# A change to a kernel

A Trainium2 kernel in Tile. Each change is traced through the code before it is run; then its result is given, and at the end why.

## The inputs

From the reference program:

~~~python
D_MODEL = 1024
BATCH = 1
SEQ = 128
DEPTH = 2
DEC_BATCH = 1
DEC_SEQ = 512
PAST_LEN = 128
GRID_W = 64
MIX_HALF = D_MODEL // 2
H_RET = 4
DV_RET = MIX_HALF // H_RET
DK_RET = DV_RET // 2
RET_CHUNK = 128
H_DIFF = 4
DV_DIFF = MIX_HALF // H_DIFF
DH_DIFF = DV_DIFF // 2
Q_BLOCK = 128
H_SWA = 8
KV_SWA = 2
SWA_GROUP = H_SWA // KV_SWA
DH_SWA = MIX_HALF // H_SWA
WINDOW = 128
SWA_BLOCK = 128
H_GLA = 4
DV_GLA = MIX_HALF // H_GLA
DK_GLA = DV_GLA // 2
GLA_RANK = 16
GLA_TAU = 16.0
GLA_CHUNK = 16
D_FF = 4 * D_MODEL
ROPE_BASE = 10000.0
N_EVEN = (DEPTH + 1) // 2
N_ODD = DEPTH // 2
ALPHA = (2 * DEPTH) ** 0.25
BETA = (8 * DEPTH) ** -0.25
EVEN_SPLITS = (H_RET * DK_RET, H_RET * DK_RET, H_RET * DV_RET, H_RET * DV_RET,
               H_DIFF * 2 * DH_DIFF, H_DIFF * 2 * DH_DIFF, H_DIFF * DV_DIFF)
ODD_SPLITS = (H_SWA * DH_SWA, KV_SWA * DH_SWA, KV_SWA * DH_SWA, H_GLA * DK_GLA, H_GLA * DK_GLA,
              H_GLA * DV_GLA, H_GLA * DV_GLA, 2 * GLA_RANK)
~~~

The reference program's inputs, by name, type and shape:

~~~text
x_prompt: float32 [1, 128, 1024]
x_sample: float32 [1, 512, 1024]
c: float32 [1, 1024]
state_ret: float32 [1, 1, 2, 4, 64, 128]
cache_diff_k: float32 [1, 1, 4, 2, 128, 64]
cache_diff_v: float32 [1, 1, 4, 128, 128]
cache_swa_k: float32 [1, 1, 2, 128, 64]
cache_swa_v: float32 [1, 1, 2, 128, 64]
state_gla: float32 [1, 1, 2, 4, 64, 128]
c_ctx: float32 [1024]
w_mod: float32 [2, 1024, 6144]
b_mod: float32 [2, 6144]
ln_g: float32 [2, 2, 1024]
ln_b: float32 [2, 2, 1024]
w_in_even: float32 [1, 1024, 3072]
w_out_even: float32 [1, 1024, 1024]
ret_decay: float32 [1, 2, 4]
diff_lam: float32 [1, 4, 64]
w_in_odd: float32 [1, 1024, 2336]
w_out_odd: float32 [1, 1024, 1024]
swa_sink: float32 [1, 8]
gla_w2: float32 [1, 2, 16, 256]
gla_b: float32 [1, 2, 256]
w_ff1: float32 [2, 1024, 4096]
w_ff2: float32 [2, 4096, 1024]
~~~

## The kernel

This version passes the check below. Parts that the changes do not touch are left out, as marked.

~~~python
from contextlib import ExitStack
import numpy as np
import concourse.bass as bass
import concourse.tile as tile
from concourse import mybir
from concourse._compat import with_exitstack
F32 = mybir.dt.float32
F32R = mybir.dt.float32r
I32 = mybir.dt.int32
AF = mybir.ActivationFunctionType
ALU = mybir.AluOpType
AX = mybir.AxisListType
PSUM = bass.MemoryType.PSUM
DRAM = bass.MemoryType.DRAM
P = 128
NT = 5
TOK = NT * P
D = 1024
KT = 8
HN = 320
ALPHA = 4.0 ** 0.25
LAM_INIT = 0.2
EPS = 1e-5
QS = 0.125
SLOT = 648
UW = 1024
NEG = -1e30
# ... lines 28 to 37 stand in the diff
NSMALL = 6
C_ID = 0
C_RC = C_ID + 128
C_RS = C_RC + 256
C_SW = C_RS + 256
C_KP = C_SW + 256
C_ALL = C_KP + 2
R_DF, R_DB, R_MF, R_MB, R_ALL = 0, 128, 256, 384, 512
V_C = 0
V_CC = 8
V_G = 16
V_B = 48
# ... lines 50 to 52 left out
def _consts():
    c = np.zeros((P, C_ALL), np.float32)
    i = np.arange(P)
    c[:, C_ID:C_ID + 128] = np.eye(P, dtype=np.float32)
# ... lines 57 to 64 left out
    c[:, C_RC:C_RC + 256] = rc.reshape(P, 256)
# ... lines 66 to 87 left out
class Order:
    def __init__(self, background):
        self.now = self.t = 0.0
        self.chains = []
        self.banks = [0.0, 0.0]
# ... lines 93 to 95 left out
    def take(self):
        i = self.accs.index(min(self.accs))
        if self.accs[i] < 1e30:
            self.now = max(self.now, self.accs[i])
# ... lines 100 to 102 left out
    def product(self, time):
        self.now += time
        self.t = max(self.t, self.now + 0.15)
    def busy(self, engine, time):
        spans = [x for x in self.spans.get(engine, []) if x[1] > self.now]
# ... lines 108 to 114 left out
    def spawn(self, gen, after=None):
        self.chains.append([gen, self.t if after is None else self.now + after, None, False])
# ... lines 117 to 152 left out
    def idle(self):
        later = [x for x in [c[1] for c in self.chains] + self.banks if self.now < x < 1e29]
        self.now = min(later) if later else self.now + 1.0
    def gemm(self, step, cond=None):
        while self.run_ready() or (cond is not None and not cond()):
            if not any(self.ready(c) for c in self.chains) and cond is not None and not cond():
                self.idle()
        self.t = self.now
        self.background()
        self.t = self.now
        step()
        self.give()
# ... lines 165 to 170 left out
        self.engine, self.name, self.order, self.fixed, self.rates = engine, name, order, fixed, rates
# ... lines 172 to 178 left out
class Group:
    def __init__(self, order, width):
        self.order, self.width, self.active, self.todo = order, width, 0, []
    def add(self, gens):
        self.todo += gens
        self.fill()
    def fill(self):
        while self.todo and self.active < self.width:
            self.active += 1
            self.order.spawn(self.wrap(self.todo.pop(0)))
    def wrap(self, gen):
        yield from gen
# ... lines 191 to 193 left out
def trunk_kernel(ctx: ExitStack, tc: tile.TileContext, io: dict, layers: int = 2, stop: str = ""):
    nc = tc.nc
    ctx.enter_context(tc.manual_schedule(engines={mybir.EngineType.PE}))
    const = ctx.enter_context(tc.tile_pool(name="const", bufs=1))
    hpool = ctx.enter_context(tc.tile_pool(name="hpool", bufs=4))
    gpool = ctx.enter_context(tc.tile_pool(name="gpool", bufs=NSLOT))
    mraw = ctx.enter_context(tc.tile_pool(name="mraw", bufs=MRAW))
    wraw = ctx.enter_context(tc.tile_pool(name="wraw", bufs=NRAW))
    wspl = ctx.enter_context(tc.tile_pool(name="wspl", bufs=NSPL))
    small = ctx.enter_context(tc.tile_pool(name="small", bufs=NSMALL))
    dram = ctx.enter_context(tc.tile_pool(name="dram", bufs=1, space=DRAM))
    ps_acc = ctx.enter_context(tc.tile_pool(name="ps_acc", bufs=4, space=PSUM))
    ps_s = ctx.enter_context(tc.tile_pool(name="ps_s", bufs=2, space=PSUM))
    uid = [0]
    def nm(s):
        uid[0] += 1
        return f"{s}_{uid[0]}"
    def slot(s):
        return gpool.tile([P, SLOT], F32, tag="g", name=nm(s))
    def sm(s, shape):
        return small.tile(shape, F32, tag="s" + "x".join(map(str, shape[1:])), name=nm(s))
    def acc(s):
        order.take()
        return ps_acc.tile([P, 512], F32, tag="acc", name=nm(s))
    def pss(s):
        return ps_s.tile([P, 1024], F32, tag="s", name=nm(s))
    load = nc.sync.dma_start
    def pin(i):
        if PIN and mod_hold[0]:
            tc.keep_in_program_order(i)
    order = Order(lambda: background())
# ... lines 225 to 227 left out
    def mm(o, a, b, **kw):
        nc.tensor.matmul(o, a, b, **kw)
        n = int(np.prod(b.shape[1:]))
        if a.dtype == F32R:
            c = n if n >= 256 else 4 * n
        else:
            c = max(n, 64) * 4 / max(1, P // int(np.prod(a.shape[1:])))
        order.product(c / 2400.0)
    def transpose(o, a):
        nc.tensor.transpose(o, a, ident)
        order.product(0.107)
    vec_tt = dve.tensor_tensor
    stt = dve.scalar_tensor_tensor
    def tcol(t):
        return slice(P * t, P * t + P)
    cst = const.tile([P, C_ALL], F32, name="cst")
# ... lines 244 to 249 stand in the diff
    dve.memset(ones, 1.0)
    cs = const.tile([P, KT, 32], F32, name="cs")
    dve.memset(cs, 0.0)
    th = const.tile([P, 16], F32, name="th")
    act.activation(th, vec[:, V_C:V_C + 16], AF.Tanh, scale=0.5)
    dve.tensor_scalar(th, th, 1.0, 0.5, op0=ALU.add, op1=ALU.mult)
    for r in range(2):
        vec_tt(cs[:, :, r], th[:, 8 * r:8 * r + 8], vec[:, 8 * r:8 * r + 8], op=ALU.mult)
    class Unit:
        def __init__(self, src, kt, n):
            self.src, self.kt, self.n = src, kt, n
        def load(self):
            tot = self.kt * self.n
            self.raw = wraw.tile([P, UW], F32, tag="wraw", name=nm("wraw"))
            load(self.raw[:, :tot], self.src)
            self.there = order.now + LOAD
        def split(self):
            tot = self.kt * self.n
            raw, self.raw = self.raw, None
            hi = wspl.tile([P, UW], F32R, tag="whi", name=nm("whi"))
            lo = wspl.tile([P, UW], F32R, tag="wlo", name=nm("wlo"))
            pin(act.copy(hi[:, :tot], raw[:, :tot]))
            pin(vec_tt(lo[:, :tot], raw[:, :tot], hi[:, :tot].bitcast(F32), op=ALU.subtract))
            self.time = order.t
            self.hi = hi[:, :tot].rearrange("p (k n) -> p k n", k=self.kt)
            self.lo = lo[:, :tot].rearrange("p (k n) -> p k n", k=self.kt)
    class Piece:
# ... lines 277 to 279 left out
        def hi(self, k, s=slice(None)):
            u, j = self.where[k]
            return u.hi[:, j, s]
# ... lines 283 to 286 left out
    class ModChunk:
        def __init__(self, l, c):
            self.l, self.c, self.raw = l, c, {}
        def load(self, k):
            self.raw[k] = mraw.tile([P, 512], F32, tag="mraw", name=nm("wmod"))
            load(self.raw[k], io["w_mod"][self.l, self.c, k])
        def step(self, k):
            raw = self.raw.pop(k)
            if k == KT - 2:
                self.b = slot("brow")
                load(self.b[0:64, :512], io["b_mod"][self.l, 512 * self.c:512 * self.c + 512].partition_broadcast(64))
            if k == 0:
                self.A = [slot("moda"), slot("moda")]
            a0, a1 = (a[:, :512] for a in self.A)
            if k == 0:
                act.activation(a0, raw, AF.Copy, scale=cs[:, k, 0:1])
                pool.tensor_scalar(a1, raw, cs[:, k, 1:2], 0.0, op0=ALU.mult, op1=ALU.add)
            else:
                if self.l == 0 and k % 8 not in MIX:
                    tmp = slot("modp")[:, :512]
                    act.activation(tmp, raw, AF.Copy, scale=cs[:, k, 0:1])
                    pool.tensor_tensor(a0, a0, tmp, op=ALU.add)
                else:
                    stt(a0, raw, cs[:, k, 0:1], a0, op0=ALU.mult, op1=ALU.add)
                pool.tensor_scalar(raw, raw, cs[:, k, 1:2], 0.0, op0=ALU.mult, op1=ALU.add)
                pool.tensor_tensor(a1, a1, raw, op=ALU.add)
            if k == KT - 1:
                order.spawn(self.finish(), order.t - order.now + FIN)
        def finish(self):
            l, a = self.l, self.c % 2
            kind = self.c // 2
            if a == 0:
                mods[l, kind] = dram.tile([2, 2, 512], F32, name=nm("mrow"))
            ps = acc("modps")
            b = self.b
            for r in range(2):
                mm(ps[32 * r:32 * r + 32, :], ones[:, 0:32], self.A[r][:, :512], start=True, stop=True)
            dve.tensor_tensor(b[0:64, :512], ps[0:64, :], b[0:64, :512], op=ALU.add)
            for r in range(2):
                load(mods[l, kind][r:r + 1, a, :], b[32 * r:32 * r + 1, :512])
# ... lines 327 to 333 left out
    done = set()
# ... lines 335 to 375 left out
    def load_unit():
        units[pos[2]].load()
        pos[2] += 1
    def split_unit():
        if pos[0] == pos[2]:
            load_unit()
        units[pos[0]].split()
        pos[0] += 1
# ... lines 384 to 396 left out
        for _ in range(2):
# ... lines 398 to 407 left out
    def use(key, oldest=None):
# ... lines 409 to 413 left out
    class FT:
# ... lines 415 to 417 left out
        def hi(self, k, c):
# ... lines 419 to 430 left out
    def gemm_tok(ps, hi, lo, w, n, ks, t, o=0):
# ... lines 432 to 437 left out
    def gemm_feat(o, ft, w, f0, c):
        fs = slice(f0, f0 + 128)
        for k in range(KT):
            mm(o, w.hi(k, fs), ft.hi(k, c), start=(k == 0), stop=False)
            mm(o, w.hi(k, fs), ft.lo(k, c), start=False, stop=False)
            mm(o, w.lo(k, fs), ft.hi(k, c), start=False, stop=(k == KT - 1))
# ... lines 444 to 448 left out
    def project(key, ft, post, n=256, cond=None):
        for t in range(NT):
            def step():
                w = use(key)
                ps = acc("proj")
                gemm_tok(ps, ft.hi, ft.lo, w, n, range(KT), t)
                post(t, ps)
            order.gemm(step, cond and (lambda: cond(t)))
    def project_feat(key, ft, post):
        for f in range(2):
            for half in range(2):
                def step():
                    w = use(key)
# ... lines 462 to 464 left out
                order.gemm(step)
    def later(f, after=None):
        def gen():
            f()
            yield 0.0
        order.spawn(gen(), after)
    def rsqrt(v, shape, iters=3):
        y = sm("rsq", shape)
        a = sm("rsqa", shape)
        dve.tensor_scalar(y.bitcast(I32), v.bitcast(I32), 1, None, op0=ALU.logical_shift_right)
        dve.tensor_scalar(y.bitcast(I32), y.bitcast(I32), -1.0, float(0x5F3759DF), op0=ALU.mult, op1=ALU.add)
        for _ in range(iters):
            vec_tt(a, y, y, op=ALU.mult)
            stt(a, a, -0.5, v, op0=ALU.mult, op1=ALU.mult)
            stt(y, a, 1.5, y, op0=ALU.add, op1=ALU.mult)
        return y
    X = {}
    def bc_row(dst, src):
        load(dst, src.partition_broadcast(P))
    def gate_rows(l, i):
        rows = []
        for r in range(2):
            rows.append([])
            for a in range(2):
                t = slot("gate")
                bc_row(t[:, :512], mods[l, 2 + 3 * i][r, a, :])
                rows[r].append(t)
        return rows
    def ln_rows(l, i):
        rows = []
        for src in (io["ln_g"], io["ln_b"]):
            rows.append([])
            for a in range(2):
                t = slot("lnrow")
                bc_row(t[:, :512], src[l, i, 512 * a:512 * a + 512])
                rows[-1].append(t)
        return rows
    def norm_cols(l, i):
# ... lines 503 to 506 left out
        A = const.tile([P, 8, 2], F32, name=nm("A"))
        B = const.tile([P, 8, 2], F32, name=nm("B"))
        dve.tensor_scalar(A, sc, 1.0, None, op0=ALU.add)
        vec_tt(B, A, bcol, op=ALU.mult)
        vec_tt(B, B, sh, op=ALU.add)
        vec_tt(A, A, gcol, op=ALU.mult)
        return A, B
    def gated(t, a, ps, rows, first, c=slice(0, 512)):
        g = rows[1 if t == 0 else 0][a][:, c]
        tmp = slot("tmp")[:, c]
        x = X[t][a][:, c]
        vec_tt(tmp, ps, g, op=ALU.mult)
        if first:
# ... lines 520 to 548 stand in the diff
            for a, c0, c1 in ((0, 0, 256), (0, 256, 512), (1, 0, 512)) if t == NT - 1 else ((0, 0, 512), (1, 0, 512)):
                c, far = slice(c0, c1), 512 * a + c1 <= cut
                x, g, b = X[t][a][:, c], rows[0][a][:, c], rows[1][a][:, c]
                if far:
                    act.activation(x, x, AF.Identity, scale=r, bias=nmr)
                    pool.tensor_tensor(x, x, g, op=ALU.mult)
                    pool.tensor_tensor(x, x, b, op=ALU.add)
                else:
                    stt(x, x, mv[:, 0:1], g, op0=ALU.subtract, op1=ALU.mult)
# ... lines 558 to 567 stand in the diff
        for k in range(KT):
            transpose(tp[:, tcol(k)], xn[k // 4][:, tcol(k % 4)])
        r_ = 1 if t == 0 else 0
        for a in range(2):
            h = slot("h32")
            for b in range(4):
                k = 4 * a + b
                act.activation(h[:, tcol(b)], tp[:, tcol(k)], AF.Identity,
                                     scale=A[:, k, r_:r_ + 1], bias=B[:, k, r_:r_ + 1])
# ... lines 577 to 591 stand in the diff
    def load_x(h):
        xt = [slot("xT") for _ in range(4)]
        for k in range(4):
            load(xt[k][:, :TOK], io["xT"][4 * h + k])
        return xt
    def mod_row(ps):
        row = slot("mrow")
        act.copy(row[:, :256], ps[:, :256])
        return row
    def mod_cols(h, row):
        tp = acc("modT")
        for e in range(2):
            transpose(tp[:, tcol(e)], row[:, tcol(e)])
        for s in range(2):
            o = V_BM + 8 * s + 4 * h
            vec_tt(first_mod[:, s, 4 * h:4 * h + 4, :].rearrange("p (b e) r -> p e b r", e=2),
                   tp[:, :256].rearrange("p (e s b r) -> p e s b r", e=2, s=2, b=2)[:, :, s, :, 0:2],
                   vec[:, o:o + 4].rearrange("p (b e) -> p e b", e=2).unsqueeze(3).broadcast_to([P, 2, 2, 2]), op=ALU.add)
        dve.tensor_scalar(sc1[:, 4 * h:4 * h + 4, :], first_mod[:, 1, 4 * h:4 * h + 4, :], 1.0, None, op0=ALU.add)
    def modulated(h, xt):
        for t in range(NT):
            r_ = 1 if t == 0 else 0
# ... lines 614 to 621 stand in the diff
            vec_tt(ft.l[h][:, :, tcol(t)], h4, hi.bitcast(F32), op=ALU.subtract)
    early = [pss("early"), pss("early"), acc("early")]
    def early_bank(t):
        return early[t // 2][:, 512 * (t % 2):512 * (t % 2) + 512]
    def early_part(t, h):
        for n in range(2):
            w, o, c = pieces[0, EVEN[n]], early_bank(t)[:, 256 * n:256 * n + 256], tcol(t)
            for k in range(4 * h, 4 * h + 4):
# ... lines 630 to 661 stand in the diff
        w = maps * 64
        C = cst[:, C_RC + 64 * (t - 1):C_RC + 64 * t].unsqueeze(1).broadcast_to([P, maps, 64])
        S = cst[:, C_RS + 64 * (t - 1):C_RS + 64 * t].rearrange("p (r h f) -> p r h f", r=2, h=2)
        a = slot("ropea")
        vec_tt(a[:, :w].rearrange("p (m d) -> p m d", m=maps), ps.rearrange("p (m d) -> p m d", m=maps), C, op=ALU.mult)
        b = a[:, w:2 * w].rearrange("p (m r h f) -> p m r h f", m=maps, r=2, h=2)
        v = ps.rearrange("p (m r h f) -> p m r h f", m=maps, r=2, h=2)
        for h in range(2):
            vec_tt(b[:, :, :, h, :], v[:, :, :, 1 - h, :],
                   S[:, :, h, :].unsqueeze(1).broadcast_to([P, maps, 2, 16]), op=ALU.mult)
        return a
    def transposed(s, src, n=NT):
        parts = []
        for c0, c1 in ((0, min(4, n)), (4, n)):
            if c1 > c0:
# ... lines 677 to 679 left out
                parts.append((slice(128 * c0, 128 * c1), tp[:, :128 * (c1 - c0)]))
        return parts
    def head_norm(o_list, gate_list, mulc, rs0=None):
        n = len(o_list) * NT
        mv = sm("hmv", [P, n, 2])
        for a, o in enumerate(o_list):
            for t in range(NT):
                st = sm("hbn", [P, 6])
                dve.bn_stats(st, o[:, tcol(t)])
                dve.bn_aggr(mv[:, a * NT + t, :], st)
        ve = sm("hve", [P, n])
        if rs0 is not None:
            s2 = sm("hs2", [P, n])
            vec_tt(s2, rs0, rs0, op=ALU.mult)
            vec_tt(ve, mv[:, :, 1], s2, op=ALU.mult)
            dve.tensor_scalar(ve, ve, EPS, None, op0=ALU.add)
        else:
            dve.tensor_scalar(ve, mv[:, :, 1], EPS, None, op0=ALU.add)
        r = rsqrt(ve, [P, n])
        if rs0 is not None:
            vec_tt(r, r, rs0, op=ALU.mult)
        if mulc != 1.0:
            dve.tensor_scalar(r, r, mulc, None, op0=ALU.mult)
        nmr = sm("nmr", [P, n])
        stt(nmr, mv[:, :, 0], -1.0, r, op0=ALU.mult, op1=ALU.mult)
        for a, o in enumerate(o_list):
            for t in range(NT):
                j = a * NT + t
                act.activation(o[:, tcol(t)], o[:, tcol(t)], AF.Identity, scale=r[:, j:j + 1], bias=nmr[:, j:j + 1])
            if gate_list is not None:
                pool.tensor_tensor(o[:, :TOK], o[:, :TOK], gate_list[a][:, :TOK], op=ALU.mult)
    def gate_project(key, ft, L):
        def post(t, ps):
# ... lines 713 to 715 left out
            act.activation(th_[:, :256], ps[:, :256], AF.Tanh, scale=0.5)
            for b in range(2):
                stt(L.sg[b][:, tcol(t)], th_[:, tcol(b)], 1.0, ps[:, tcol(b)], op0=ALU.add, op1=ALU.mult)
        project(key, ft, post)
        def ready():
            L.gated = True
        later(ready)
    def value_post(vs, out=None):
        def post(t, ps):
            if not vs:
                vs.extend([slot("v"), slot("v")])
            for b in range(2):
                act.copy(vs[b][:, tcol(t)], ps[:, tcol(b)])
                if out is not None and t == 0:
                    load(out[b], vs[b][:, 0:128])
        return post
    def value_project(key, ft, vs, out=None):
        project(key, ft, value_post(vs, out))
    class Linear:
        def __init__(self, q, s_in, s_out):
            self.q, self.s_in, self.s_out = q, s_in, s_out
            self.vs, self.gated, self.free, self.done = [], False, False, False
        def start(self):
            q = self.q
            S = self.S = [slot("Sf"), slot("Sb")]
            for d in range(2):
                c = 0 if d == 0 else 3
                load(S[d][:, tcol(c)], self.s_in[d, 2 * q:2 * q + 2].rearrange("h k e -> (h k) e"))
        def states(self, kws, decay):
            q, S = self.q, self.S
            for d in range(2):
                tiles = (1, 2, 3, 0) if d == 0 else (4, 3, 2, 0)
                u = acc("U")
                for i, t in enumerate(tiles):
                    for b in range(2):
                        mm(u[64 * b:64 * b + 64, tcol(i)], kws[d][:, 128 * t + 64 * b:128 * t + 64 * b + 64],
                           self.vs[b][:, tcol(t)], start=True, stop=True)
                for i, t in enumerate(tiles[:3]):
                    c = t - 1
                    n = c + 1 if d == 0 else c - 1
                    stt(S[d][:, tcol(n)], S[d][:, tcol(c)], decay(d, t), u[:, tcol(i)], op0=ALU.mult, op1=ALU.add)
                so = slot("so")
                act.copy(so[:, :128], u[:, tcol(3)])
                load(self.s_out[d, 2 * q:2 * q + 2].rearrange("h k e -> (h k) e"), so[:, :128])
        def outputs(self, b, qd, ST):
# ... lines 761 to 765 left out
            for t in range(1, NT):
                oc = po[:, tcol(t - 1)]
                mm(oc, ST[b][:, tcol(t)], vs[b][:, tcol(t)], start=True, stop=False)
                for d in range(2):
                    mm(oc, qd[d][pr, tcol(t)], S[d][pr, tcol(t - 1)], start=False, stop=(d == 1))
            act.copy(self.o[b][:, 128:640], po)
            p0 = acc("po0")
            mm(p0[:, :128], ST[b][:, 0:128], vs[b][:, 0:128], start=True, stop=True)
            act.copy(self.o[b][:, 0:128], p0[:, :128])
        def tail(self, cat, k):
            yield lambda: self.gated
            yield
            head_norm(self.o, self.sg, 0.5)
            yield
            for b in range(2):
                cat.put(k + b, transposed("catT", self.o[b]))
                yield
            yield
            self.done = True
    def v3(e):
        return e[:, :TOK].rearrange("p (t c) -> p t c", t=NT)
    def bc3(e):
        return e.unsqueeze(1).broadcast_to([P, NT, 128])
    def even_mixer(ft, cat, out_half):
        dls = slot("dl")
        dl = dls[:, :256]
        bc_row(dl, io["diff_lam"])
        pr = dls[:, 256:384].rearrange("p (a d) -> p a d", a=2)
        d4 = dl.rearrange("p (a b d) -> p a b d", a=2, b=2)
        vec_tt(pr, d4[:, :, 0, :], d4[:, :, 1, :], op=ALU.mult)
        ls = const.tile([P, 2], F32, name="ls")
        dve.reduce_sum(ls, pr, axis=AX.X)
        act.activation(ls, ls, AF.Exp)
        nlam = const.tile([P, 1], F32, name="nlam")
        vec_tt(nlam, ls[:, 1:2], ls[:, 0:1], op=ALU.subtract)
        dve.tensor_scalar(nlam, nlam, -LAM_INIT, None, op0=ALU.add)
        dec = const.tile([P, 2, 2], F32, name="dec")
        QW = slot("QW")
        KW = const.tile([P, 2, 4], F32, name="KW")
        DM = slot("DM")
        def decays():
            rd = const.tile([P, 8], F32, name="rd")
            bc_row(rd, io["ret_decay"])
            rc, rc2 = slot("rdec"), slot("rdec2")
            load(rc[:, :R_ALL], io["rdec"])
            load(rc2[:, :256], io["rdec2"])
            act.activation(rd, rd, AF.Exp)
            dve.tensor_scalar(rd, rd, -1.0, None, op0=ALU.mult)
            rdv = rd.rearrange("p (d q b) -> p d q b", d=2, q=2)
            lgc = const.tile([P, 2, 2], F32, name="lgc")
            for b in range(2):
                dve.tensor_copy(lgc[64 * b:64 * b + 64, :, :], rdv[64 * b:64 * b + 64, :, :, b])
            act.activation(dec, lgc, AF.Exp, scale=128.0)
            for q in range(2):
                for d in range(2):
                    act.activation(QW[:, tcol(2 * q + d)], rc2[:, tcol(d)], AF.Exp, scale=lgc[:, d, q:q + 1])
            for d in range(2):
                act.activation(KW[:, d, :], rd[:, 4 * d:4 * d + 4], AF.Exp, scale=cst[:, C_KP + d:C_KP + d + 1])
            dve.tensor_scalar(KW, KW, QS, None, op0=ALU.mult)
            DB = slot("DB")
            for h in range(4):
                act.activation(DM[:, tcol(h)], rc[:, R_DF:R_DF + 128], AF.Exp, scale=rd[:, h:h + 1])
                act.activation(DB[:, tcol(h)], rc[:, R_DB:R_DB + 128], AF.Exp, scale=rd[:, 4 + h:5 + h])
# ... lines 829 to 832 left out
        R = [Linear(q, io["state_ret"], io["o_ret"]) for q in range(2)]
# ... lines 834 to 839 left out
        def ret_chain(q):
# ... lines 841 to 844 left out
            for c, tp in transposed("kwT", kT):
                n = tp.shape[-1] // 128
                for d in range(2):
                    vec_tt(L.kw[d][:, c].rearrange("p (t b e) -> p t b e", b=2, e=64),
# ... lines 849 to 851 left out
            for b in range(2):
                yield "s"
                s = pss("rs")
                p_ = slice(64 * b, 64 * b + 64)
                for t in range(NT):
                    mm(s[:, tcol(t)], kT[p_, tcol(t)], qT[p_, tcol(t)], start=True, stop=True)
                vec_tt(v3(L.ST[b]), v3(s), bc3(DM[:, tcol(2 * q + b)]), op=ALU.mult)
            L.qd = [slot("qf"), slot("qb")]
            for d in range(2):
                vec_tt(v3(L.qd[d]), v3(qT), bc3(QW[:, tcol(2 * q + d)]), op=ALU.mult)
            yield
            L.states(L.kw, lambda d, t: dec[:, d, q:q + 1])
            yield
            L.outputs(0, L.qd, L.ST)
            L.outputs(1, L.qd, L.ST)
            yield from L.tail(cat, 2 * q)
        V = {}
        H = [dict(left=NT) for _ in range(4)]
        def qk_post(h):
            st = H[h]
            st["qT"], st["kT"], st["ck"] = slot("qT"), slot("kT"), slot("ck")
            load(st["ck"][:, 0:128], io["ckT"][h])
            load(st["ck"][:, 128:256], io["cache_diff_v"][h])
            def post(t, ps):
                qk = slot("qk")
                if t == 0:
                    act.copy(qk[:, :256], ps[:, :256])
                    for m in range(2):
                        load(io["o_dk"][h, m], qk[:, 128 + 64 * m:192 + 64 * m])
                else:
                    a = rope(ps[:, :256], t, 4)
                    vec_tt(qk[:, :256], a[:, :256], a[:, 256:512], op=ALU.add)
# ... lines 884 to 889 left out
                later(turn)
# ... lines 891 to 893 left out
        def value_args(h):
            V[h] = []
            return V[h], [io["o_dv"][h], io["o_dv"][h + 1]]
# ... lines 897 to 899 left out
        def diff_unit(h, t):
            st = H[h]
            if "o" not in st:
                st["o"] = slot("od")
                st["sums"] = const.tile([P, NT, 2], F32, name=nm("sums"))
# ... lines 905 to 910 left out
            for m in range(2):
                yield "s"
                pr_ = slice(64 * m, 64 * m + 64)
                s = pss("sd")
                if t == 0:
                    mm(s[:, 0:128], qT[pr_, tcol(0)], kT[pr_, 0:128], start=True, stop=True)
                else:
                    mm(s[:, 0:512], qT[pr_, tcol(t)], kT[pr_, 128:640], start=True, stop=True)
                    mm(s[:, 512:640], qT[pr_, tcol(t)], ck[pr_, 0:128], start=True, stop=True)
                mx = sm("mx", [P, 1])
                dve.reduce_max(mx, s[:, :nk], axis=AX.X)
                dve.tensor_scalar(mx, mx, -QS, None, op0=ALU.mult)
                p = slot("p")
                act.activation(p[:, :nk], s[:, :nk], AF.Exp, scale=QS, bias=mx,
                                     accum_out=sums[:, t, m:m + 1])
                pm.append(p)
                order.hold = order.t
            cr = sm("cr", [P, 1])
            dve.reciprocal(cr, sums[:, t, 1:2])
            stt(cr, cr, nlam, sums[:, t, 0:1], op0=ALU.mult, op1=ALU.mult)
            stt(pm[0][:, :nk], pm[1][:, :nk], cr, pm[0][:, :nk], op0=ALU.mult, op1=ALU.add)
            yield
            wT = slot("wTs")
            parts = transposed("wT", pm[0], nk // 128)
            if t > 0:
                (_, A), (_, B) = parts
                act.copy(wT[:, 0:256], A[:, 0:256])
                dve.tensor_copy(wT[:, 256:512], A[:, 256:512])
                act.copy(wT[:, 512:640], B)
            else:
                act.copy(wT[:, 0:128], parts[0][1])
            yield
            po = acc("odp")
            for b in range(nk // 128):
                vv = v[:, 0:128] if t == 0 else (v[:, tcol(b + 1)] if b < 4 else cv)
                mm(po[:, :128], wT[:, tcol(b)], vv, start=(b == 0), stop=(b == nk // 128 - 1))
            act.copy(o[:, tcol(t)], po[:, :128])
            st["left"] -= 1
            if st["left"] == 0:
                order.spawn(diff_tail(h))
        def diff_tail(h):
            st = H[h]
            rs0 = sm("rs0", [P, NT])
            dve.reciprocal(rs0, st["sums"][:, :, 0])
            head_norm([st["o"]], None, 1.0 - LAM_INIT, rs0)
            yield
            cat.put(4 + h, transposed("catT", st["o"]))
            yield
            st["done"] = True
# ... lines 960 to 975 stand in the diff
        later(lambda: diff(0), 2.0)
        qk(1)
        later(lambda: diff(1), 3.5)
        values(2)
        qk(2)
        later(lambda: diff(2), 3.5)
        rqk(0)
        qk(3)
        later(lambda: diff(3), 3.5)
        value_project((0, "RV0"), ft, R[0].vs)
        order.spawn(ret_chain(0))
        rqk(1)
        value_project((0, "RV1"), ft, R[1].vs)
        gate_project((0, "RG0"), ft, R[0])
        order.spawn(ret_chain(1))
        gate_project((0, "RG1"), ft, R[1])
        out_half(0, lambda: all("done" in st for st in H))
        return lambda: R[0].done and R[1].done
    def odd_mixer(ft, cat, out_half):
        ns = const.tile([P, 8], F32, name="nsink")
        sk = const.tile([P, 8], F32, name="sink")
        bc_row(sk, io["swa_sink"])
        dve.tensor_scalar(ns, sk, -1.0, None, op0=ALU.mult)
        w2 = slot("w2")[0:32, :512].rearrange("p (d c) -> p d c", d=2)
        dve.memset(w2, 0.0)
        for d in range(2):
            load(w2[16 * d:16 * d + 16, d, :], io["gla_w2"][d])
        skT = [slot("skT"), slot("skT")]
        sv = slot("sv")
        glT = slot("glT")
        ckv = slot("ckv")
        for m in range(2):
            load(ckv[:, tcol(m)], io["cskT"][m])
        load(ckv[:, 256:384], io["csv"])
        def skv_post(t, ps):
            kk = slot("kk")
            k4 = kk[:, :256].rearrange("p (m u d) -> p m u d", m=2, u=2)
            if t == 0:
                for u in range(2):
                    act.copy(k4[:, :, u, :], ps[:, :128].rearrange("p (m d) -> p m d", m=2))
                for m in range(2):
                    load(io["o_sk"][m], k4[:, m, 0, :])
# ... lines 1018 to 1024 left out
            if t == 0:
                for m in range(2):
                    load(io["o_sv"][m], sv[:, 64 * m:64 * m + 64])
# ... lines 1028 to 1035 left out
            later(turn)
        G = [Linear(q, io["state_gla"], io["o_gla"]) for q in range(2)]
        def gqk(q):
            L = G[q]
            L.qk = [slot("gqT"), slot("gkT")]
            def post(f, c, ps):
                act.activation(L.qk[f][:, c], ps, AF.Copy, scale=(QS if f == 0 else 1.0))
            project_feat((1, f"GQK{q}"), ft, post)
        def gates(q):
            L = G[q]
            es, ms = [], []
            for d in range(2):
                bcol = vec[:, V_GB + 2 * d + q:V_GB + 2 * d + q + 1]
                e, mn = slot("ge"), slot("gm")
                for half in range(2):
                    c = slice(HN * half, HN * half + HN)
                    s = acc("z")
                    mm(s[:, :HN], w2[:, d, 128 * q:128 * q + 128], glT[0:32, c], start=True, stop=True)
                    act.activation(e[:, c], s[:, :HN], AF.Abs, bias=bcol)
                    dve.tensor_scalar(mn[:, c], s[:, :HN], bcol, 0.0, op0=ALU.add, op1=ALU.min)
                es.append(e)
                ms.append(mn)
            for d in range(2):
                act.activation(es[d][:, :TOK], es[d][:, :TOK], AF.Exp, scale=-1.0)
            for d in range(2):
                act.activation(es[d][:, :TOK], es[d][:, :TOK], AF.Ln, bias=1.0)
            L.A = []
            for d in range(2):
                ev = es[d][:, :TOK]
                vec_tt(ev, ms[d][:, :TOK], ev, op=ALU.subtract)
                A = slot("gA")
                A3 = A[:, :NT * 129].rearrange("p (t c) -> p t c", t=NT)
                pool.memset(A3[:, :, 0:1], 0.0)
                for t in range(NT):
                    dve.tensor_tensor_scan(A3[:, t, 1:129], ones, ev[:, tcol(t)], 0.0, op0=ALU.mult, op1=ALU.add)
                L.A.append(A3)
        def gla_chain(q):
            L = G[q]
            def diag(b):
# ... lines 1075 to 1079 left out
                for t in range(NT):
# ... lines 1081 to 1167 left out
        def sq(m):
# ... lines 1169 to 1310 left out
    def out_projection(l, cat, env, h, t, a):
        ks = OUT_TILES[l][4 * h:4 * h + 4]
        cut = h == 1 and t == NT - 1 and a == 1
        for n in range(2):
# ... lines 1315 to 1318 left out
            if cut:
                c = slice(256 * n, 256 * n + 256)
                gated(t, a, ps[:, c], env["rows"], False, c)
        if not cut:
            gated(t, a, ps, env["rows"], h == 0)
    def squared(src, hi, lo, r):
        act.activation(r, src, AF.Relu)
        act.activation(hi, r, AF.Square)
        vec_tt(r, r, r, op=ALU.mult)
        vec_tt(lo, r, hi.bitcast(F32), op=ALU.subtract)
    def layer(l, ft, xd):
        last_layer = l + 1 == layers
        cat = Cat()
        env = {}
        done.discard("half")
        def out_half(h, cond):
            order.drain(cond)
            need_mods(l, (2,))
            env["rows"] = gate_rows(l, 0)
            for a in range(2):
                for t in range(NT):
                    def step():
                        if a == 0:
                            X[t] = [None, None]
                        X[t][a] = slot("x")
                        src = io["x"][t * P:(t + 1) * P, 512 * a:512 * a + 512] if l == 0 else xd[t][a]
                        load(X[t][a][:, :512], src)
                        out_projection(l, cat, env, 0, t, a)
                    order.gemm(step)
        cond = (even_mixer if l == 0 else odd_mixer)(ft, cat, out_half)
        ln = ln_rows(l, 0)
        need_mods(l, (3, 4))
        mod_hold[0] = True
        A, B = norm_cols(l, 0)
        ft = FT("h")
        for t in range(NT):
            for a in range(2):
                order.gemm(lambda: out_projection(l, cat, env, 1, t, a), cond)
            order.spawn(norm(t, ln, ft, A, B, False, ("m", l, t)))
        del cat, env
        rows = None
        for g in range(8):
            last = g == 7
            parts = [(slot("ghi")[:, :TOK].bitcast(F32R), slot("glo")[:, :TOK].bitcast(F32R)) for _ in range(4)]
            if g == 0:
                mod_hold[0] = False
                for c, last_t in ((slice(0, 256), 1), (slice(256, TOK), NT - 1)):
                    for f in range(4):
# ... lines 1367 to 1371 left out
                        order.gemm(step, lambda: all(("m", l, t) in done for t in range(last_t + 1)))
                need_mods(l, (5,))
                mod_left[1] = 0
                rows = gate_rows(l, 1)
            else:
                for f in range(4):
                    sp = pss("ff") if f < 2 else None
                    for half in range(2):
# ... lines 1380 to 1385 left out
                        order.gemm(step)
                    if f < 2:
                        squared(two(sp), *[two2(x) for x in (*parts[f], slot("relu2")[:, :TOK])])
            def mlp_block(t, nh):
                w = use((l, "2", g, nh), (l, "2", g, 0) if last else None)
                c = tcol(t)
                for n in (slice(0, 256), slice(256, 512)) if last and t == NT - 1 and nh else (slice(0, 512),):
                    ps = acc("fps")[:, n]
                    for f in range(4):
                        hv, lv = parts[f]
                        mm(ps, hv[:, c], w.hi(f, n), start=(f == 0), stop=False)
                        mm(ps, hv[:, c], w.lo(f, n), start=False, stop=False)
                        mm(ps, lv[:, c], w.hi(f, n), start=False, stop=(f == 3))
                    gated(t, nh, ps, rows, g == 0, n)
# ... lines 1400 to 1406 stand in the diff
                if not last_layer:
                    need_mods(l + 1, (0, 1))
# ... lines 1409 to 1428 stand in the diff
        ft, xd = layer(l, ft, xd)
_OUTS = [("y", (640, 1024)), ("o_ret", (2, 4, 64, 128)), ("o_dk", (4, 2, 128, 64)), ("o_dv", (4, 128, 128)),
         ("o_sk", (2, 128, 64)), ("o_sv", (2, 128, 64)), ("o_gla", (2, 4, 64, 128))]
def _pieces(w, groups):
    out = []
    for cols in groups:
        a = np.concatenate([w[:, s:e] for s, e in cols], axis=1)
        out.append(a.reshape(8, 128, -1).transpose(1, 0, 2).reshape(128, -1))
    return out
def _units(w):
    return np.moveaxis(w.reshape(*w.shape[:-1], 2, UW), -2, -3)
def _layout(i):
# ... lines 1441 to 1446 left out
    a["consts"], a["rdec"], a["rdec2"], a["gmask"] = _consts()
# ... lines 1448 to 1453 left out
    a["w_mod0"] = wm[0, :, :2048].reshape(8, 128, 2, 2, 2, 256).transpose(3, 0, 1, 2, 4, 5).reshape(2, 8, 128, 1024)
# ... lines 1455 to 1496 left out
    sk = np.asarray(i["cache_swa_k"])[0, 0].transpose(0, 2, 1)
    a["cskT"] = np.concatenate([sk, sk], axis=1)
    a["csv"] = np.asarray(i["cache_swa_v"])[0, 0].transpose(1, 0, 2).reshape(128, 128)
    return {k: np.ascontiguousarray(v, dtype=np.float32) for k, v in a.items()}
def kernel(**inputs):
# ... lines 1502 to 1507 left out
    io = {}
    for name, a in arrays.items():
        io[name] = nc.dram_tensor(f"in_{name}", a.shape, _mybir.dt.from_np(a.dtype), kind="ExternalInput").ap()
    for name, shape in _OUTS:
        io[name] = nc.dram_tensor(f"out_{name}", shape, F32, kind="ExternalOutput").ap()
# ... lines 1513 to 1519 left out
~~~

## The check

Each version is built for the chip and then run in the instruction-level simulator with its race detector on. The run must end, and the outputs must be finite and agree with the reference within bounds. A version can fail by a data race, a semaphore race, a deadlock, NaN or inf, wrong values, a read of memory that it has not written, or a refusal by the build. The simulator fills memory that was never written with NaN and refuses most reads of bytes that still belong to an earlier tile. Tile gives a tile its slot at its first write; tiles of one tag take their slots in the order in which the code first writes them, while other ready work may be reordered; a deadlock over slots is found when the kernel is built.

## Change 1, to the kernel above

~~~diff
--- before.py
+++ after.py
@@ -28,10 +28,15 @@
 NSLOT = 39
 NRAW = 3
 PIN = False
-EARLY = (2, 5)
+EARLY = (0, 2, 5, 8, 8)
+START = 40.0
 LOAD = 4.0
 NSPL = 5
 MOD_SPACE = (4.0, 3.6)
+XN_POOL = 2
+LO_POOL = 0
+UPD = 12.0
+DRS = False
 FIN = 4.0
 MIX = ()
 MRAW = 3
@@ -244,6 +249,7 @@
     vec = const.tile([P, V_ALL], F32, name="vec")
     load(vec, io["vecs"])
     ident = cst[:, C_ID:C_ID + 128]
+    load(ident, io["consts"][:, C_ID:C_ID + 128])
     eps_t = const.tile([P, 1], F32, name="eps_t")
     dve.memset(eps_t, EPS)
     ones = const.tile([P, 128], F32, name="ones")
@@ -520,29 +526,37 @@
             stt(x, x, ALPHA, tmp, op0=ALU.mult, op1=ALU.add)
         else:
             vec_tt(x, x, tmp, op=ALU.add)
-    def norm(t, rows, ft, A, B, final, key):
+    def norm(t, rows, ft, A, B, final, key, xd=None):
         cuts = [(0, 0, 512), (1, 0, 512)] if t < NT - 1 else [(0, 0, 256), (0, 256, 512), (1, 0, 256), (1, 256, 512)]
         st = sm("bn", [P, 4, 6])[:, :len(cuts), :]
         mv = sm("mv", [P, 2])
         for i, (a, c0, c1) in enumerate(cuts):
             dve.bn_stats(st[:, i, :], X[t][a][:, c0:c1])
         dve.bn_aggr(mv, st)
-        ve = sm("ve", [P, 1])
-        sq = sm("sq", [P, 1])
-        act.activation(sq, mv[:, 1:2], AF.Sqrt, bias=eps_t)
-        dve.tensor_scalar(ve, mv[:, 1:2], EPS, None, op0=ALU.add)
-        r = sm("r", [P, 1])
-        q = sm("q", [P, 1])
-        dve.reciprocal(r, sq)
-        vec_tt(q, r, r, op=ALU.mult)
-        stt(q, q, -0.5, ve, op0=ALU.mult, op1=ALU.mult)
-        stt(r, q, 1.5, r, op0=ALU.add, op1=ALU.mult)
+        if DRS:
+            ve = sm("ve", [P, 1])
+            dve.tensor_scalar(ve, mv[:, 1:2], EPS, None, op0=ALU.add)
+            r = rsqrt(ve, [P, 1])
+        else:
+            ve = sm("ve", [P, 1])
+            sq = sm("sq", [P, 1])
+            act.activation(sq, mv[:, 1:2], AF.Sqrt, bias=eps_t)
+            dve.tensor_scalar(ve, mv[:, 1:2], EPS, None, op0=ALU.add)
+            r = sm("r", [P, 1])
+            q = sm("q", [P, 1])
+            dve.reciprocal(r, sq)
+            vec_tt(q, r, r, op=ALU.mult)
+            stt(q, q, -0.5, ve, op0=ALU.mult, op1=ALU.mult)
+            stt(r, q, 1.5, r, op0=ALU.add, op1=ALU.mult)
         nmr = sm("nmr", [P, 1])
         stt(nmr, mv[:, 0:1], -1.0, r, op0=ALU.mult, op1=ALU.mult)
         if not final:
             xn = [slot("xn"), slot("xn")]
             for a in range(2):
-                act.activation(xn[a][:, :512], X[t][a][:, :512], AF.Identity, scale=r, bias=nmr)
+                if a < XN_POOL:
+                    pool.tensor_scalar(xn[a][:, :512], X[t][a][:, :512], r, nmr, op0=ALU.mult, op1=ALU.add)
+                else:
+                    act.activation(xn[a][:, :512], X[t][a][:, :512], AF.Identity, scale=r, bias=nmr)
         time = order.t
         if final:
             cut = (1024, 1024, 1024, 512, 256)[t]
@@ -558,10 +572,17 @@
                     stt(x, x, r, b, op0=ALU.mult, op1=ALU.add)
                 load(io["y"][t * P:(t + 1) * P, 512 * a + c.start:512 * a + c.stop], x)
             return
-        for a in range(2):
-            x = X[t][a][:, :512]
-            pool.tensor_tensor(x, xn[a][:, :512], rows[0][a][:, :512], op=ALU.mult)
-            pool.tensor_tensor(x, x, rows[1][a][:, :512], op=ALU.add)
+        def update():
+            for a in range(2):
+                x = X[t][a][:, :512]
+                pool.tensor_tensor(x, xn[a][:, :512], rows[0][a][:, :512], op=ALU.mult)
+                pool.tensor_tensor(x, x, rows[1][a][:, :512], op=ALU.add)
+            done.add(("x", *key))
+            yield
+            if xd is not None:
+                for a in range(2):
+                    load(xd[a], X[t][a][:, :512])
+        order.spawn(update(), UPD)
         yield order.until(time)
         yield "s"
         tp = pss("lnT")
@@ -577,15 +598,18 @@
             h4 = h[:, :512].rearrange("p (b c) -> p b c", b=4)
             hi = ft.h[a][:, :, tcol(t)]
             act.copy(hi, h4)
-            vec_tt(ft.l[a][:, :, tcol(t)], h4, hi.bitcast(F32), op=ALU.subtract)
+            (pool if a < LO_POOL and t < NT - 1 else dve).tensor_tensor(ft.l[a][:, :, tcol(t)], h4, hi.bitcast(F32), op=ALU.subtract)
         yield
         done.add(key)
     first_mod = const.tile([P, 2, 8, 2], F32, name="first_mod")
     sc1 = const.tile([P, 8, 2], F32, name="sc1")
     ft = FT("h0")
+    raws = {}
+    def load_mod0(h, k):
+        raws[h, k] = wspl.tile([P, UW], F32, tag=("whi", "wlo")[k % 2], name=nm("wmod0"))
+        load(raws[h, k], io["w_mod0"][h, k])
     def matvec(h, k, ps):
-        raw = wraw.tile([P, UW], F32, tag="wraw", name=nm("wmod0"))
-        load(raw, io["w_mod0"][h, k])
+        raw = raws.pop((h, k))
         for j in range(4):
             mm(ps[32 * j:32 * j + 32, :256], cs[:, k, :], raw[:, 256 * j:256 * j + 256],
                start=(k == 0), stop=(k == KT - 1))
@@ -614,8 +638,11 @@
             h32 = slot("h32")
             for b in range(4):
                 k = 4 * h + b
-                act.activation(h32[:, tcol(b)], xt[b][:, tcol(t)], AF.Identity, scale=sc1[:, k, r_:r_ + 1],
-                               bias=first_mod[:, 0, k, r_:r_ + 1])
+                scale, bias = sc1[:, k, r_:r_ + 1], first_mod[:, 0, k, r_:r_ + 1]
+                if b % 2:
+                    pool.tensor_scalar(h32[:, tcol(b)], xt[b][:, tcol(t)], scale, bias, op0=ALU.mult, op1=ALU.add)
+                else:
+                    act.activation(h32[:, tcol(b)], xt[b][:, tcol(t)], AF.Identity, scale=scale, bias=bias)
             h4 = h32[:, :512].rearrange("p (b c) -> p b c", b=4)
             hi = ft.h[h][:, :, tcol(t)]
             dve.tensor_copy(hi, h4)
@@ -630,32 +657,39 @@
                 mm(o, ft.hi(k, c), w.hi(k), start=(k == 0 and n == 0), stop=False)
                 mm(o, ft.hi(k, c), w.lo(k), start=False, stop=False)
                 mm(o, ft.lo(k, c), w.hi(k), start=False, stop=(k == KT - 1 and n == 1))
+    for k in range(KT):
+        load_mod0(0, k)
+    xt = load_x(0)
+    for u in range(2):
+        load_unit()
+    for k in range(KT):
+        load_mod0(1, k)
+    xt1 = load_x(1)
+    load_unit()
     ps = acc("mod0")
     for k in range(KT):
         matvec(0, k, ps)
-    load(cst, io["consts"])
-    xt = load_x(0)
+    mod_cols(0, mod_row(ps))
+    modulated(0, xt)
     for u in range(2):
         split_unit()
-    mod_cols(0, mod_row(ps))
-    modulated(0, xt)
+    load_unit()
+    load(cst[:, C_RC:], io["consts"][:, C_RC:])
     ps = acc("mod0")
     for k in range(KT):
+        for t in range(NT):
+            if EARLY[t] == k:
+                early_part(t, 0)
         matvec(1, k, ps)
-        if k == 3:
-            xt = load_x(1)
-        if k in EARLY:
-            early_part(EARLY.index(k), 0)
     row = mod_row(ps)
+    early_part(3, 0)
+    mod_cols(1, row)
+    modulated(1, xt1)
     for u in range(2):
         split_unit()
-    for t in range(len(EARLY), 4):
-        early_part(t, 0)
-    mod_cols(1, row)
-    modulated(1, xt)
     early_part(4, 0)
     order.give()
-    order.now = 42.0
+    order.now = START
     order.banks = [1e30, 1e30]
     mod_left[0] = order.now
     def rope(ps, t, maps):
@@ -960,16 +994,14 @@
         def diff(h):
             units_d.add([diff_unit(h, t) for t in (1, 2, 3, 4, 0)])
         posts = [qk_post(0), value_post(*value_args(0))]
-        for tiles in ((0, 1), (2, 3), (4,)):
+        for t in range(NT):
             def step():
                 use((0, EVEN[1]), (0, EVEN[0]))
-                for t in tiles:
-                    early_part(t, 1)
-                for t in tiles:
-                    for n in range(2):
-                        posts[n](t, early_bank(t)[:, 256 * n:256 * n + 256])
-                if len(tiles) > 1:
-                    order.banks[tiles[0] // 2] = order.t
+                early_part(t, 1)
+                for n in range(2):
+                    posts[n](t, early_bank(t)[:, 256 * n:256 * n + 256])
+                if t in (1, 3):
+                    order.banks[t // 2] = order.t
             order.gemm(step)
         del early[:]
         decays()
@@ -1400,7 +1432,7 @@
             if not last:
                 for nh in range(2):
                     for t in range(NT):
-                        order.gemm(lambda: mlp_block(t, nh))
+                        order.gemm(lambda: mlp_block(t, nh), lambda: ("x", "m", l, t) in done)
             else:
                 ln = ln_rows(l, 1)
                 ft_n = A = B = None
@@ -1409,20 +1441,14 @@
                     mod_hold[0] = True
                     A, B = norm_cols(l, 1)
                     ft_n = FT("h")
+                xd = [[dram.tile([P, 512], F32, name=nm("xd")) for _ in range(2)] for _ in range(NT)]
                 for t in range(NT):
                     for nh in range(2):
                         order.gemm(lambda: mlp_block(t, nh))
-                    order.spawn(norm(t, ln, ft_n, A, B, last_layer, ("h", l, t)))
+                    order.spawn(norm(t, ln, ft_n, A, B, last_layer, ("h", l, t), xd[t]))
         if last_layer:
             order.drain(lambda: not order.chains)
             return None, None
-        xd = []
-        for t in range(NT):
-            xd.append([])
-            for a in range(2):
-                d_ = dram.tile([P, 512], F32, name=nm("xd"))
-                later(lambda d_=d_, t=t, a=a: load(d_, X[t][a][:, :512]), 8.0)
-                xd[t].append(d_)
         return ft_n, xd
     xd = None
     for l in range(layers):
~~~

### Trace

1. The hunks, in order.
- Constants: `EARLY` becomes per-tile `(0, 2, 5, 8, 8)`; `START`, `XN_POOL = 2`, `LO_POOL = 0`, `UPD`, `DRS = False` are new.
- `load(ident, ...)`: columns 0:128 of `cst` get their own DMA.
- `norm`: new argument `xd`; `xn` is written by `pool.tensor_scalar` with `r`, `nmr`.
- The Pool update of `X[t]` moves into a spawned generator `update()`, which also stores to `xd`.
- `ft.l` subtract: engine chosen by `LO_POOL`.
- `load_mod0`: `w_mod0` tiles move from tag `wraw` to tags `whi`/`wlo` of `wspl` (bufs 5), kept in `raws`.
- `modulated`: odd `b` on Pool.
- Prologue: all 16 `load_mod0`, both `load_x`, three `load_unit` come first; the `cst` load is cut to `C_RC:`; `early_part` calls are moved.
- `even_mixer`: the early second half goes one tile per step.
- `mlp_block` waits on `("x", "m", l, t)` for `g < 7`.
- `xd` tiles are made in the last group, before its `mlp_block` steps; the later stores are removed.

2. `cst`. `ident` is columns 0:128 and `C_RC = 128`, so the two loads cover all columns. The first reader of `ident` is `transpose` in `mod_cols(0)`, after its load. `rope` and `decays` read `C_RC` upward, after the second load. Closed.

3. New Pool operands. `xn`, `X`, `h32`, `xt` are `gpool` slots; `r`, `nmr`, `sc1`, `first_mod` are fp32 `[P, 1]` views in SBUF. The Trainium skill, page "PSUM — Partial Sum Buffer", bars GpSimd from PSUM; none of these operands lies there. `ModChunk.step` already uses one pointer scalar on Pool; on two pointer scalars for GpSimd the Trainium skill does not say. `DRS = False` keeps the old `Sqrt` lines, and `a < 0` never holds, so `ft.l` stays on `dve`.

4. Tag counts in `wspl`. `("whi", "wlo")[k % 2]` sends k = 0, 2, 4, 6 to `whi` and k = 1, 3, 5, 7 to `wlo`. Size is `[P, 1024]` at 4 bytes, equal to the split tiles, so the slots do not grow. First writes of `whi` in code order:
- 1 to 4: (0,0), (0,2), (0,4), (0,6);
- 5 to 8: (1,0), (1,2), (1,4), (1,6);
- 9, 10: `hi` of units 0, 1;
- 11, 12: `hi` of units 2, 3.
`wlo` has the same sequence with odd k.

5. Slot hand-over with `NSPL = 5`. Tiles 1 to 5 take the five slots at once. Tile 6, (1,2), needs a release; `matvec(0, 0, ps)` frees (0,0). Tiles 7 and 8 take the slots of (0,2) and (0,4). Tile 9 (unit 0) takes that of (0,6), free after `matvec(0, 6)`. At that point `whi` holds (1,0), (1,2), (1,4), (1,6) and unit 0 `hi`. Tile 10, unit 1 `hi`, can only be written after one of these five is released. The earliest is (1,0), whose sole reader is `matvec(1, 0, ps)`. In `wlo` the holders are (1,1), (1,3), (1,5), (1,7) and unit 0 `lo`; unit 1 `lo` waits for `matvec(1, 1, ps)`.

6. PE order. `tc.manual_schedule(engines={mybir.EngineType.PE})` keeps the PE stream as written, and the Trainium skill, page "TensorE: Matmul & The Clock Gate", states that matmuls start and end in program order. In the second loop the inner `for t` stands before `matvec(1, k, ps)`. At k = 0, `EARLY[0] == 0`, so `early_part(0, 0)` is emitted before `matvec(1, 0, ps)`. At k = 2 comes `early_part(1, 0)`, at k = 5 `early_part(2, 0)`; 8 never matches.

7. Which units does `early_part(0, 0)` read? It loops `for n in range(2)` over `pieces[0, EVEN[n]]` with `w.hi(k)`, `w.lo(k)` for k = 0..3. A piece is 8 × 256 columns, 2048 values; `_units` cuts it into 2 units of `UW = 1024`, so one unit holds four k. Half 0 of two pieces therefore lies in two different units. The lines that build `units` and `where` are left out. `self.hi` exists only after `split()`, and exactly two splits, units 0 and 1, precede this call. So the two units read are 0 and 1, whatever the list order within them.

8. The cycle. The matmuls of `early_part(0, 0)` that read unit 1 wait for `act.copy(hi[:, :tot], raw[:, :tot])` of unit 1. That write waits for a `whi` slot. Releases could come from (1,0) to (1,6), read by `matvec(1, k)` later on the PE, or from unit 0 `hi`, read again by `early_part(1..4, 0)`, also later. Could unit 1 take a slot ahead of (1,6)? Tiles of one tag are first written in code order, so it cannot. Every release lies behind the blocked matmul. In the old code the `w_mod0` tiles sat in `wraw` and the first early part came at k = 2; even k = 2 would find both slots free here, but k = 0 does not.

9. `wraw` (3 slots). Units 0, 1, 2 load first; the fourth `load_unit()` follows the splits and waits for unit 0's raw tile, released by its split. No second cycle here.

10. PSUM flags in the early banks. Bank of tile t: `start=(k == 0 and n == 0)` clears it once; n = 1 overwrites its own clear columns; half 1 accumulates. `early_part(3, 0)` and `(4, 0)` run once each, so all five tiles get half 0. The `mod0` accumulator is another `acc` tile. Live `acc` tiles: `early[2]`, `mod0`, `modT`, within 4. Per-tile posts read one bank while the next tile's matmuls write the other bank.

11. `update()`. For `g = 0..6`, `mlp_block` waits on `("x", "m", l, t)`, which matches `("x", *key)` with key `("m", l, t)`; `gated` then scales the updated `X`. The key is added after the four Pool instructions are traced. For key `("h", l, t)` the store to `xd[t][a]` follows the update in the same generator; the next layer reads it in `out_half`, after the mixer, far beyond `UPD = 12.0`. On the last layer `final` returns before `update`, and the `xd` tiles go unused. `xn` slots live longer, which raises `gpool` pressure; that total cannot be formed from the printed lines.

12. Weighing. The slot cycle of steps 5 to 8 holds on every schedule and sits in the prologue: unit 1's `hi` needs the slot that `matvec(1, 0, ps)` frees, and the fixed PE order puts its reader first. A deadlock over slots is found at build, before any simulated access. A refusal of the two-pointer Pool instruction or `gpool` pressure are only possible and rank below. The forecast is a deadlock.

Verdict before the run: it deadlocks (chance of passing: 7 in 100).

### Result

The version deadlocked.

~~~text
DeadlockException: Deadlock detected!
Tile whi_45_244 (needed by I-246, InstTensorCopy from kernel.py::182) is waiting for a slot of tag 'whi' of pool 'wspl' (bufs=5); all of that tag's slots are held by whi_43_240, wmod0_22_138, wmod0_24_142, wmod0_26_146, wmod0_28_150.
Tile wraw_66_473 (needed by I-474, InstDMACopy from kernel.py::270) is waiting for a slot of tag 'wraw' of pool 'wraw' (bufs=3); all of that tag's slots are held by wraw_21_136, wraw_34_162, wraw_47_248.
Tile wmod_82_564 (needed by I-565, InstDMACopy from kernel.py::298) is waiting for a slot of tag 'mraw' of pool 'mraw' (bufs=3); all of that tag's slots are held by wmod_71_511, wmod_72_513, wmod_73_515.
If the tiles on a line above must be live at the same time, raise bufs= for their tag or give some of them another tag.
  line 1539, in kernel: with _tile.TileContext(nc) as tc:
~~~

## Trying a fix

Step 8 found it. whi_45_244 is unit 1's hi; whi_43_240 is unit 0's, and wmod0_22_138, wmod0_24_142, wmod0_26_146 and wmod0_28_150 are the even second-half weights. The first part must follow matvec(1, 0) and, for wlo, matvec(1, 1): k = 2.

~~~diff
--- before.py
+++ after.py
@@ -29,5 +29,5 @@
 NRAW = 3
 PIN = False
-EARLY = (0, 2, 5, 8, 8)
+EARLY = (2, 2, 5, 8, 8)
 START = 40.0
 LOAD = 4.0
~~~

Before early_part(0, 0) the PE now runs matvec(1, 0) and matvec(1, 1), which free one whi and one wlo slot for unit 1. Units 2 and 3 then take slots of later weights, all read before early_part(4, 0). No tile or byte is added. The wraw and mraw lines should be consequences of the stall. The remaining risk is hidden: longer-lived xn tiles among 39 gpool slots, and Pool's pointer scalars. Chance of passing: 80 in 100.

The patched version passed the check.

The pass bears out the forecast: with k = 2 neither the `whi` stall nor the `wraw` and `mraw` waits remain; the patched version was not run on a chip. The patch cures the fault for the check. It gives up two positions of `early_part(0, 0)`, which now follows `matvec(1, 0)` and `matvec(1, 1)`; its four later siblings keep their places. `NSPL = 6` is not another place: it needs 8 KiB more per partition, which the pools do not leave in SBUF.

## Why change 1 failed

The rule comes from the message and from the slot rules of the check: a tile may wait for a slot only if a holder can be released by work that does not itself wait for that tile. Here the releases are matmuls, so one of them must stand, in the fixed PE order, before the first matmul that reads the waiting tile. Before the change `w_mod0` sat in `wraw`, loaded inside `matvec`, so `whi` and `wlo` held only split tiles, and no half-1 weight could hold a `whi` or `wlo` slot that a split needs. The build finds the cycle; the wait is circular in the code itself.

On a chip. The build stops while the instructions are being ordered, so no program exists and nothing reaches a chip.

The trace in hindsight. Steps 5 to 8 decided it, and they hold: the holders that step 5 lists match the message in number and kind. Step 7 inferred the two units from left-out lines for `units` and `where`; the message and the pass agree with it. Step 8's remark that k = 2 would suffice was borne out by the patched version. Step 9 saw no separate `wraw` cycle, and with the stall gone none appeared. The pass also settles, for the check, the two-pointer Pool `tensor_scalar` doubt of step 3 and the `gpool` doubt of step 11, since the patched version keeps both; it shows nothing of them for the chip.

To carry over. When early loads are moved into a tag that later tiles also use, list that tag's first writes against `bufs`. Then check that the matmul freeing a slot is not emitted, in a fixed PE order, after a matmul that needs the waiting tile.
